# Earlier projections on TensorE and ScalarE ahead of the bias-tile turn, and a reordered MoE routing section on VectorE

A Trainium2 kernel in raw Bass, reviewed for correctness before it was run.

## The reference

~~~python
import math
import jax
import jax.numpy as jnp
from jax import lax
import numpy as np
D_MODEL = 1024
BATCH = 1
SEQ = 256
DEPTH = 1
NORM_EPS = 1e-5
ATT_HEAD_DIM = 128
ATT_HEADS_PER_GROUP = 4
DILATED_GROUPS = ((128, 1), (512, 4), (2048, 16))
N_ATT_GROUPS = len(DILATED_GROUPS)
N_ATT_HEADS = N_ATT_GROUPS * ATT_HEADS_PER_GROUP
ATT_OUT_WIDTH = ATT_HEADS_PER_GROUP * ATT_HEAD_DIM
REL_BUCKETS = 32
REL_MAX_DIST = 2048
RET_HEADS = 4
RET_DK = 128
RET_DV = 256
RET_CHUNK = 128
ROPE_BASE = 10000.0
PROJ_SPLITS = (
    N_ATT_HEADS * ATT_HEAD_DIM, N_ATT_HEADS * ATT_HEAD_DIM, N_ATT_HEADS * ATT_HEAD_DIM,
    RET_HEADS * RET_DK, RET_HEADS * RET_DK,
    RET_HEADS * RET_DV, RET_HEADS * RET_DV,
    D_MODEL, D_MODEL,
)
PROJ_WIDTH = sum(PROJ_SPLITS)
PROJ_OFFSETS = tuple(int(v) for v in np.cumsum(PROJ_SPLITS)[:-1])
N_EXPERTS = 32
TOP_K = 4
D_EXPERT = 1024
SWIGLU_LIMIT = 7.0
SWIGLU_ALPHA = 1.702
MOE_BLOCK = 256
kernel_name = "hybrid_dilated_retention_moe_block"
def rmsnorm(x, g):
    xf = x.astype(jnp.float32)
    y = xf * lax.rsqrt(jnp.mean(xf * xf, axis=-1, keepdims=True) + NORM_EPS)
    return (y * g.astype(jnp.float32)).astype(x.dtype)
def t5_bucket(dist):
    max_exact = REL_BUCKETS // 2
    d_f = jnp.maximum(dist, 1).astype(jnp.float32)
    large = max_exact + (jnp.log(d_f / max_exact) / math.log(REL_MAX_DIST / max_exact)
                         * (REL_BUCKETS - max_exact)).astype(jnp.int32)
    large = jnp.minimum(large, REL_BUCKETS - 1)
    return jnp.where(dist < max_exact, dist, large)
def dilated_window_attention(q, k, v, rel_bias, dilation, n_steps):
    B, S, H, E = q.shape
    L = S // dilation
    nb = -(-L // n_steps)
    Lp = nb * n_steps
    def to_blocks(t):
        t = t.reshape(B, L, dilation, H, E).transpose(0, 2, 1, 3, 4)
        t = jnp.pad(t, ((0, 0), (0, 0), (0, Lp - L), (0, 0), (0, 0)))
        return t.reshape(B, dilation, nb, n_steps, H, E)
    def with_prev(t):
        prev = jnp.pad(t, ((0, 0), (0, 0), (1, 0), (0, 0), (0, 0), (0, 0)))[:, :, :-1]
        return jnp.concatenate([prev, t], axis=3)
    qb = to_blocks(q)
    kw = with_prev(to_blocks(k))
    vw = with_prev(to_blocks(v))
    qi = jnp.arange(n_steps)[:, None]
    kj = jnp.arange(2 * n_steps)[None, :]
    step_dist = qi + n_steps - kj
    band = (step_dist >= 0) & (step_dist <= n_steps)
    key_step = jnp.arange(nb)[:, None] * n_steps + kj - n_steps
    valid = band[None] & (key_step >= 0)[:, None, :]
    bias = rel_bias[t5_bucket(jnp.maximum(step_dist, 0) * dilation)]
    bias = bias.astype(jnp.float32).transpose(2, 0, 1)
    scale = E ** -0.5
    logits = jnp.einsum('brnqhe,brnkhe->brnhqk', qb, kw).astype(jnp.float32) * scale + bias
    logits = jnp.where(valid[None, None, :, None], logits, -jnp.inf)
    m = jnp.max(logits, axis=-1, keepdims=True)
    p = jnp.exp(logits - m)
    denom = jnp.sum(p, axis=-1)
    o = jnp.einsum('brnhqk,brnkhe->brnqhe', p, vw.astype(jnp.float32))
    o = o / denom.transpose(0, 1, 2, 4, 3)[..., None]
    lse = (m[..., 0] + jnp.log(denom)).transpose(0, 1, 2, 4, 3)
    o = o.reshape(B, dilation, Lp, H, E)[:, :, :L].transpose(0, 2, 1, 3, 4).reshape(B, S, H, E)
    lse = lse.reshape(B, dilation, Lp, H)[:, :, :L].transpose(0, 2, 1, 3).reshape(B, S, H)
    return o, lse
def rotary(t):
    S, E = t.shape[1], t.shape[-1]
    inv = ROPE_BASE ** (-jnp.arange(0, E, 2, dtype=jnp.float32) / E)
    ang = jnp.arange(S, dtype=jnp.float32)[:, None] * inv[None]
    cos = jnp.cos(ang)[None, :, None, :]
    sin = jnp.sin(ang)[None, :, None, :]
    tf = t.astype(jnp.float32)
    t1, t2 = tf[..., 0::2], tf[..., 1::2]
    return jnp.stack([t1 * cos - t2 * sin, t1 * sin + t2 * cos], axis=-1).reshape(t.shape)
def retention_chunkwise(q, k, v):
    B, S, H, dk = q.shape
    dv = v.shape[-1]
    C = RET_CHUNK
    nc = S // C
    log_g = jnp.log(1.0 - 2.0 ** (-5.0 - jnp.arange(H, dtype=jnp.float32)))
    idx = jnp.arange(C, dtype=jnp.float32)
    diff = idx[:, None] - idx[None, :]
    decay = jnp.where(diff >= 0, jnp.exp(jnp.maximum(diff, 0.0)[None] * log_g[:, None, None]), 0.0)
    xi = jnp.exp((idx + 1.0)[:, None] * log_g[None])
    zeta = jnp.exp((C - 1.0 - idx)[:, None] * log_g[None])
    g_chunk = jnp.exp(C * log_g)
    qc = q.reshape(B, nc, C, H, dk)
    kc = k.reshape(B, nc, C, H, dk)
    vc = v.reshape(B, nc, C, H, dv)
    scores = jnp.einsum('bnihd,bnjhd->bnhij', qc, kc) * decay
    inner = jnp.einsum('bnhij,bnjhe->bnihe', scores, vc)
    def step(R, xs):
        q_n, k_n, v_n = xs
        cross = jnp.einsum('bihd,bhde->bihe', q_n, R) * xi[None, :, :, None]
        R = R * g_chunk[None, :, None, None] + jnp.einsum('bjhd,bjhe->bhde', k_n * zeta[None, :, :, None], v_n)
        return R, cross
    R0 = jnp.zeros((B, H, dk, dv), jnp.float32)
    _, cross = lax.scan(step, R0, (qc.transpose(1, 0, 2, 3, 4), kc.transpose(1, 0, 2, 3, 4),
                                   vc.transpose(1, 0, 2, 3, 4)))
    cross = cross.transpose(1, 0, 2, 3, 4)
    return (inner + cross).reshape(B, S, H, dv)
def moe_ffn(h, w_router, b_router, w1, b1, w2, b2):
    B, S, D = h.shape
    T = B * S
    M = MOE_BLOCK
    F = D_EXPERT
    xt = h.reshape(T, D)
    logits = (xt @ w_router + b_router).astype(jnp.float32)
    top_vals, top_idx = lax.top_k(logits, TOP_K)
    gates = jax.nn.softmax(top_vals, axis=-1)
    A = T * TOP_K
    e_flat = top_idx.reshape(A)
    tok_flat = jnp.broadcast_to(jnp.arange(T, dtype=jnp.int32)[:, None], (T, TOP_K)).reshape(A)
    w_flat = gates.reshape(A)
    order = jnp.argsort(e_flat)
    e_sorted = e_flat[order]
    tok_sorted = tok_flat[order]
    w_sorted = w_flat[order]
    counts = jnp.bincount(e_flat, length=N_EXPERTS)
    padded = ((counts + M - 1) // M) * M
    start = jnp.cumsum(counts) - counts
    pend = jnp.cumsum(padded)
    pstart = pend - padded
    pos = pstart[e_sorted] + jnp.arange(A) - start[e_sorted]
    nblk = -(-A // M) + N_EXPERTS
    P = nblk * M
    buf_tok = jnp.full((P,), T, jnp.int32).at[pos].set(tok_sorted)
    buf_w = jnp.zeros((P,), jnp.float32).at[pos].set(w_sorted)
    blk_expert = jnp.minimum(jnp.searchsorted(pend, jnp.arange(nblk) * M, side='right'), N_EXPERTS - 1)
    x_pad = jnp.concatenate([xt, jnp.zeros((1, D), xt.dtype)], axis=0)
    def expert_block(args):
        tok, e = args
        xb = x_pad[tok]
        gu = xb @ w1[e] + b1[e]
        gate = jnp.minimum(gu[:, :F], SWIGLU_LIMIT)
        up = jnp.clip(gu[:, F:], -SWIGLU_LIMIT, SWIGLU_LIMIT)
        act = (up + 1.0) * gate * jax.nn.sigmoid(SWIGLU_ALPHA * gate)
        return act @ w2[e] + b2[e]
    yb = lax.map(expert_block, (buf_tok.reshape(nblk, M), blk_expert))
    y = yb.reshape(P, D) * buf_w[:, None].astype(yb.dtype)
    out = jnp.zeros((T + 1, D), yb.dtype).at[buf_tok].add(y)[:T]
    return out.reshape(B, S, D).astype(h.dtype)
def setup_inputs(seed: int = 0) -> dict:
    key = jax.random.key(seed)
    ks = jax.random.split(key, 16)
    D = D_MODEL
    nrm = jax.random.normal
    ret_w = RET_HEADS * RET_DV
    return {
        "x": nrm(ks[0], (BATCH, SEQ, D), jnp.float32),
        "norm_mix_g": 1.0 + 0.02 * nrm(ks[1], (DEPTH, D), jnp.float32),
        "w_in": nrm(ks[2], (DEPTH, D, PROJ_WIDTH), jnp.float32) * D ** -0.5,
        "rel_bias": 0.5 * nrm(ks[3], (REL_BUCKETS, N_ATT_HEADS), jnp.float32),
        "w_att_branch": nrm(ks[4], (DEPTH, ATT_OUT_WIDTH, D), jnp.float32) * ATT_OUT_WIDTH ** -0.5,
        "w_ret_branch": nrm(ks[5], (DEPTH, ret_w, D), jnp.float32) * ret_w ** -0.5,
        "w_out": nrm(ks[6], (DEPTH, D, D), jnp.float32) * D ** -0.5,
        "norm_ffn_g": 1.0 + 0.02 * nrm(ks[7], (DEPTH, D), jnp.float32),
        "w_router": nrm(ks[8], (DEPTH, D, N_EXPERTS), jnp.float32) * D ** -0.5,
        "b_router": 0.01 * nrm(ks[9], (DEPTH, N_EXPERTS), jnp.float32),
        "w1": nrm(ks[10], (DEPTH, N_EXPERTS, D, 2 * D_EXPERT), jnp.float32) * D ** -0.5,
        "b1": 0.01 * nrm(ks[11], (DEPTH, N_EXPERTS, 2 * D_EXPERT), jnp.float32),
        "w2": nrm(ks[12], (DEPTH, N_EXPERTS, D_EXPERT, D), jnp.float32) * D_EXPERT ** -0.5,
        "b2": 0.01 * nrm(ks[13], (DEPTH, N_EXPERTS, D), jnp.float32),
        "norm_final_g": 1.0 + 0.02 * nrm(ks[14], (D,), jnp.float32),
    }
def reference(x, norm_mix_g, w_in, rel_bias, w_att_branch, w_ret_branch, w_out, norm_ffn_g,
              w_router, b_router, w1, b1, w2, b2, norm_final_g):
    B, S, D = x.shape
    for layer in range(DEPTH):
        h = rmsnorm(x, norm_mix_g[layer])
        proj = h @ w_in[layer]
        q_a, k_a, v_a, q_r, k_r, v_r, g_r, gate_a, gate_r = jnp.split(proj, PROJ_OFFSETS, axis=-1)
        q_a = q_a.reshape(B, S, N_ATT_HEADS, ATT_HEAD_DIM)
        k_a = k_a.reshape(B, S, N_ATT_HEADS, ATT_HEAD_DIM)
        v_a = v_a.reshape(B, S, N_ATT_HEADS, ATT_HEAD_DIM)
        outs, lses = [], []
        for g, (window, dilation) in enumerate(DILATED_GROUPS):
            hs = slice(g * ATT_HEADS_PER_GROUP, (g + 1) * ATT_HEADS_PER_GROUP)
            o_g, lse_g = dilated_window_attention(q_a[:, :, hs], k_a[:, :, hs], v_a[:, :, hs],
                                                  rel_bias[:, hs], dilation, window // dilation)
            outs.append(o_g)
            lses.append(lse_g)
        wts = jax.nn.softmax(jnp.stack(lses, axis=0), axis=0)
        att = jnp.sum(wts[..., None] * jnp.stack(outs, axis=0), axis=0)
        att = att.reshape(B, S, ATT_OUT_WIDTH).astype(x.dtype)
        q_r = rotary(q_r.reshape(B, S, RET_HEADS, RET_DK))
        k_r = rotary(k_r.reshape(B, S, RET_HEADS, RET_DK)) * RET_DK ** -0.5
        v_r = v_r.reshape(B, S, RET_HEADS, RET_DV).astype(jnp.float32)
        ret = retention_chunkwise(q_r, k_r, v_r)
        mu = jnp.mean(ret, axis=-1, keepdims=True)
        var = jnp.mean(jnp.square(ret - mu), axis=-1, keepdims=True)
        ret = (ret - mu) * lax.rsqrt(var + NORM_EPS)
        ret = (jax.nn.silu(g_r.astype(jnp.float32)) * ret.reshape(B, S, RET_HEADS * RET_DV)).astype(x.dtype)
        merged = (jax.nn.sigmoid(gate_a) * (att @ w_att_branch[layer])
                  + jax.nn.sigmoid(gate_r) * (ret @ w_ret_branch[layer]))
        x = x + merged @ w_out[layer]
        hf = rmsnorm(x, norm_ffn_g[layer])
        x = x + moe_ffn(hf, w_router[layer], b_router[layer], w1[layer], b1[layer], w2[layer], b2[layer])
    return rmsnorm(x, norm_final_g)
_drawn_inputs = setup_inputs
def setup_inputs(seed=0):
    import zlib
    import numpy as np
    out = dict(_drawn_inputs(seed))
    spreads = {}
    factors = {'b1': 8.0, 'b2': 8.0, 'norm_final_g': 2.874}
    for name, (base, spread) in spreads.items():
        noise = np.random.default_rng([zlib.crc32(name.encode()), seed]).standard_normal(out[name].shape)
        drawn = base * np.exp(spread * noise) if base else spread * noise
        out[name] = jnp.asarray(drawn.astype(out[name].dtype))
    for name, factor in factors.items():
        out[name] = (out[name] * factor).astype(out[name].dtype)
    return out
~~~

## The kernel before

This version passed the check below.

Parts that the change does not touch are left out, as marked.

~~~python
from contextlib import ExitStack
import numpy as np
import concourse.bass as bass
from concourse import mybir
ALU = mybir.AluOpType
ACT = mybir.ActivationFunctionType
AX = mybir.AxisListType
F32 = mybir.dt.float32
BF16 = mybir.dt.bfloat16
I32 = mybir.dt.int32
U32 = mybir.dt.uint32
P = 128
D = 1024
T = 256
KC = D // P
TT = T // P
EPS = 1e-5
HALF = 512
SLOTS = 4
GROUPS = 3
N_ATT_HEADS = SLOTS * GROUPS
WINDOWS = ((128, 1), (512, 4), (2048, 16))
ATT_SCALE = 128.0 ** -0.5
REL_BUCKETS, REL_MAX_DIST = 32, 2048
MASKED = -1.0e30
RH = 4
DV = 256
N_EXP = 32
TOP_K = 4
F = 1024
CAP = 64
FQ = F // P
LIMIT = 7.0
ALPHA = 1.702
MAX_EXTRA = 16
GROUP_COLS = [0, 512, 1024, 1536, 2048, 2560, 4608, 5120,
              3072, 3584, 4096, 5632, 6144, 6656, 7168,
              7680, 8192, 8704, 9216]
N_GROUPS = len(GROUP_COLS)
QK_GROUPS = 8
W_BUFS = 4
def host_constants():
# ... lines 43 to 59 left out
    slot = np.tile(np.arange(CAP, dtype=f), (P, 2))
# ... lines 61 to 68 left out
    bucket = np.where(d < exact, np.maximum(d, 0), np.minimum(large, REL_BUCKETS - 1))
    onehot = (np.arange(REL_BUCKETS)[:, None] == bucket[None]).astype(f)
    mask = np.zeros((N_ATT_HEADS, 384), f)
    for g, (window, dilation) in enumerate(WINDOWS):
        seen = (d >= 0) & (d % dilation == 0) & (d <= window)
        mask[g * SLOTS:(g + 1) * SLOTS] = np.where(seen, 0.0, MASKED)
    item = np.tile((P - np.arange(P, dtype=f)), (1, 1))
    e_of = np.tile(np.arange(N_EXP, dtype=f), (P, 1))
    return {"c_early": early, "c_lasting": lasting, "c_decay": decay, "c_onehot": onehot,
            "c_mask": mask, "c_item": item, "c_expert": e_of}
def hybrid_block_kernel(nc, x_in, g_mix, w_in, rel_bias, w_att, w_ret, w_out, g_ffn, w_router, b_router,
                        w1, b1, w2, b2, g_final, c_early, c_lasting, c_decay, c_onehot, c_mask, c_item,
                        c_expert, out):
    with ExitStack() as ctx:
        def sb(name, shape, dt=F32):
            return ctx.enter_context(nc.sbuf_tensor(name, shape, dt))
        def sem(name):
            return ctx.enter_context(nc.semaphore(name))
        ps = ctx.enter_context(nc.psum_tensor("ps", [P, 8, HALF], F32))
# ... lines 88 to 97 left out
        A_QK = sb("A_QK", [P, 8192 + 2048])
        A_W = sb("A_W", [P, 8192])
        A_PT = sb("A_PT", [P, 2304])
        gr = sb("gr", [P, TT, D])
        attT = sb("attT", [P, SLOTS, T])
        gain = sb("gain", [P, D])
        lasting = sb("lasting", [P, 4 * P + CAP])
        before_bf = sb("before_bf", [P, P], BF16)
        ones_bf = sb("ones_bf", [P, P], BF16)
        wr_sb = sb("wr_sb", [P, KC, N_EXP])
        br_sb = sb("br_sb", [P, N_EXP])
        item_sb = sb("item_sb", [1, P])
        expert_sb = sb("expert_sb", [P, N_EXP])
        g_col = sb("g_col", [P, KC])
        zeros_bf = sb("zeros_bf", [P, HALF], BF16)
        small = sb("small", [P, 192])
        ident = lasting[:, 0:P]
        slot_ids = lasting[:, 3 * P:4 * P]
        first_row = lasting[:, 4 * P:4 * P + CAP]
        qk = A_QK[:, 0:8192].rearrange("p (g c t) -> p g c t", g=QK_GROUPS, c=4)
        early = A_QK[:, 8192:8192 + 768]
# ... lines 119 to 145 left out
        rest = A_W[:, 2048:4096].rearrange("p (t d) -> p t d", t=TT)
        posm = A_QK[:, 8192:8448].rearrange("p (t c) -> p t c", t=TT)
        gates = A_QK[:, 8448:8704].rearrange("p (t c) -> p t c", t=TT)
        top = A_QK[:, 8704:8960]
        b1_row = A_W[:, 0:2048]
        XT = A_W[:, 2048:2560].rearrange("p (k s) -> p k s", k=KC)
# ... lines 152 to 158 left out
        s_w = A_W[:, 6144:6400].rearrange("p (t s) -> p t s", t=TT)
        s_one = A_W[:, 6400:6464].bitcast(BF16).rearrange("p (t s) -> p t s", t=TT)
        b2_row = A_W[:, 6464:7488]
        lists = A_W[0:1, 7744:7872]
        list_i = lists.bitcast(I32)
        mask_f = A_W[:, 4608:4672].rearrange("p (t e) -> p t e", t=TT)
        mask_bf = sb("mask_bf", [P, TT, N_EXP], BF16)
        scratch = nc.dram_tensor("bias_scratch", (N_ATT_HEADS, 384), F32, kind="Internal").ap()
        ssq, rstd = small[:, 0:2], small[:, 2:4]
# ... lines 168 to 229 left out
        s_tke = sem("gate_exps_done")
        s_mask = sem("routing_masks_ready")
        s_pos = sem("positions_done")
        s_table = sem("routing_tables_ready")
        s_zero = sem("zeros_ready")
# ... lines 235 to 240 left out
        class Steps:
            def __init__(self, name):
# ... lines 243 to 248 left out
                self.w2_used = sem(f"{name}_w2_used")
                self.slots = sem(f"{name}_slots_ready")
                self.wslots = sem(f"{name}_gated_slots_ready")
                self.gathered = sem(f"{name}_gathered")
# ... lines 253 to 264 left out
        def load_w1(sp, s, e, k):
            sp.dma_start(w1_ring[:, k, :], w1[bass.ds(e, 1), k * P:(k + 1) * P, :].rearrange("e p n -> p (e n)"))\
                .then_inc(s.w1[k], 16)
        def load_w2(sp, s, e, j):
            src = w2[bass.ds(e, 1), 2 * j * P:(2 * j + 2) * P, :].rearrange("e (q p) n -> p (e q) n", p=P)
            sp.dma_start(w2_ring[:, 2 * j:2 * j + 2, :], src).then_inc(s.w2[j], 16)
        def load_b1(sp, s, e):
            sp.dma_start(b1_row[0:1, :], b1[bass.ds(e, 1), :]).then_inc(s.b1, 16)
        def load_b2(sp, s, e):
            sp.dma_start(b2_row[0:1, :], b2[bass.ds(e, 1), :]).then_inc(s.b2, 16)
        block = ctx.enter_context(nc.Block())
        @block.sync
        def _(sp):
            for t in range(TT):
                sp.dma_start(xb[:, t, :], x_in[t * P:(t + 1) * P, :]).then_inc(s_x[t], 16)
            sp.dma_start(gain[:, :], bass.AP(g_mix.tensor, 0, [[0, P], [1, D]])).then_inc(s_gain, 16)
            sp.dma_start(lasting[:, :], c_lasting).then_inc(s_last, 16)
            def load_win(g):
# ... lines 283 to 321 left out
            load_b2(sp, main, 0)
            with sp.Fori(1, N_EXP) as e:
                sp.wait_ge(main.b1_used, e)
                load_b1(sp, main, e)
# ... lines 326 to 328 left out
                for j in range(FQ // 2):
# ... lines 330 to 332 left out
                    load_w2(sp, main, e, j)
            sp.wait_ge(main.w1_used, N_EXP * KC)
            sp.wait_ge(main.w2_used, N_EXP * (FQ // 2))
            sp.wait_ge(s_table, 1)
            n = sp.value_load(list_i[0:1, 0:1], min_val=0, max_val=MAX_EXTRA)
            with sp.If(n > 0):
                with sp.Fori(0, n) as i:
                    sp.wait_ge(s_scattered, i + N_EXP + 1)
                    e = sp.value_load(list_i[0:1, bass.ds(i + 32, 1)], min_val=0, max_val=N_EXP - 1)
                    load_b1(sp, extra, e)
                    load_b2(sp, extra, e)
# ... lines 344 to 352 left out
        def _(pool):
# ... lines 354 to 356 left out
            pool.dma_start(toep_up.rearrange("p (h c) -> p h c", h=N_ATT_HEADS),
                           bass.AP(scratch.tensor, 0, [[1, P], [384, N_ATT_HEADS], [1, T]])).then_inc(s_toep, 16)
            pool.wait_ge(s_last, 16)
            pool.tensor_copy(before_bf[:, :], lasting[:, P:2 * P]).then_inc(s_bf, 1)
# ... lines 361 to 368 left out
        def _(act):
            def store_projection(g):
                b = 2 * (g % 2)
                act.wait_ge(s_proj, g + 1)
# ... lines 373 to 378 left out
                elif g < 15:
                    if g == 13:
                        act.wait_ge(s_pt, SLOTS * GROUPS)
                    act.activation(gr[:, :, (g - 13) * HALF:(g - 12) * HALF], ps[:, b:b + 2, :], ACT.Silu).then_inc(s_proje, 1)
                else:
                    to = (gateA, gateR)[(g - 15) // 2][:, 4 * ((g - 15) % 2):4 * ((g - 15) % 2) + 4, :]
                    act.activation(to.rearrange("p c t -> p (c t)"), bank(b, 2), ACT.Sigmoid).then_inc(s_proje, 1)
            for t in range(TT):
                act.wait_ge(s_x[t], 16)
                if t:
                    act.wait_ge(s_sq, t)
                act.activation(gr[:, 0, :], xb[:, t, :], ACT.Square, accum_out=ssq[:, t:t + 1]).then_inc(s_sq, 1)
            act.wait_ge(s_ms, 1)
            act.activation(rstd, rstd, ACT.Sqrt).then_inc(s_root, 1)
            act.wait_ge(s_h, TT)
            act.dma_start(gain[:, :], bass.AP(g_ffn.tensor, 0, [[0, P], [1, D]])).then_inc(s_gain, 16)
            store_projection(0)
            act.dma_start(decay, c_decay.rearrange("p (h i) -> p h i", h=RH)).then_inc(s_decay, 16)
            act.dma_start(wr_sb[:, :, :], w_router.rearrange("(k p) e -> p k e", p=P)).then_inc(s_small, 16)
            act.dma_start(br_sb[:, :], bass.AP(b_router.tensor, 0, [[0, P], [1, N_EXP]])).then_inc(s_small, 16)
            act.dma_start(item_sb[:, :], c_item).then_inc(s_small, 16)
            act.dma_start(expert_sb[:, :], c_expert).then_inc(s_small, 16)
            with nc.allow_non_contiguous_dma(reason="1024 words, off the critical path"):
                act.dma_start(g_col[:, :], g_ffn.rearrange("(k p) -> p k", p=P)).then_inc(s_small, 16)
            store_projection(1)
            for n in range(6):
                act.wait_ge(s_flip, n + 1)
                act.activation(toep[:, 2 * n:2 * n + 2, :].rearrange("p h c -> p (h c)"), bank(4 + n % 4), ACT.Copy)\
                    .then_inc(s_flipe, 1)
            def exps(s):
                act.wait_ge(s_max, s + 1)
                act.activation(probs[:, s % 2, :, 0:P], probs[:, s % 2, :, 0:P], ACT.Exp,
                               bias=negmax[:, 2 * s:2 * s + 1], accum_out=denom[:, 2 * s:2 * s + 1]).then_inc(s_exp, 1)
                act.activation(probs[:, s % 2, :, P:384], probs[:, s % 2, :, P:384], ACT.Exp,
                               bias=negmax[:, 2 * s + 1:2 * s + 2],
                               accum_out=denom[:, 2 * s + 1:2 * s + 2]).then_inc(s_exp, 1)
            def store_pt(s):
                for g in range(GROUPS):
                    act.wait_ge(s_pt, GROUPS * s + g + 1)
                    if s >= 2:
                        act.wait_ge(s_pv, s - 1)
                    act.activation(ptb[:, s % 2, g, :], ps[:, 4 + g, 0:384], ACT.Copy).then_inc(s_pte, 1)
            for g in range(2, 10):
                store_projection(g)
            exps(0)
            for s in range(SLOTS):
                store_projection(10 + s)
                store_pt(s)
                if s + 1 < SLOTS:
                    exps(s + 1)
            store_projection(14)
            act.wait_ge(s_rv, 1)
            act.activation(rrstd, rrstd, ACT.Sqrt).then_inc(s_rr, 1)
            store_projection(15)
            store_projection(16)
            for b in range(4):
                act.wait_ge(s_rt, b + 1)
                act.activation(retT[:, 2 * b:2 * b + 2, :].rearrange("p c t -> p (c t)"), bank(4 + b), ACT.Copy)\
                    .then_inc(s_rte, 1)
            store_projection(17)
            store_projection(18)
            for t in range(TT):
                act.wait_ge(s_x2, t + 1)
                if t:
                    act.wait_ge(s_sq, TT + t)
                act.activation(junk, xb[:, t, :], ACT.Square, accum_out=ssq[:, t:t + 1]).then_inc(s_sq, 1)
            act.wait_ge(s_ms, 2)
# ... lines 446 to 453 left out
            for t in range(TT):
                act.wait_ge(s_tk, t + 1)
                act.activation(top[:, t * 64 + 16:t * 64 + 20], top[:, t * 64:t * 64 + 4], ACT.Exp,
                               bias=top[:, t * 64 + 24:t * 64 + 25],
                               accum_out=top[:, t * 64 + 25:t * 64 + 26]).then_inc(s_tke, 1)
            act.wait_ge(s_h, 2 * TT)
            act.dma_start(gain[:, :], bass.AP(g_final.tensor, 0, [[0, P], [1, D]])).then_inc(s_gain, 16)
            def store_x(s, i):
                act.wait_ge(s.gathered, i + 1)
# ... lines 463 to 469 left out
            store_x(main, 0)
            with act.Fori(0, N_EXP) as i:
                sigmoid(main, i)
                store_x(main, i + 1)
# ... lines 474 to 489 left out
        def _(pe):
# ... lines 491 to 500 left out
            def turn_bias_tiles():
                pe.wait_ge(s_early, 16)
                pe.wait_ge(s_toep, 16)
                for n in range(6):
                    if n >= 4:
                        pe.wait_ge(s_flipe, n - 3)
                    pe.matmul(bank(4 + n % 4), flip, toep_up[:, n * HALF:(n + 1) * HALF], start=True, stop=True)\
                        .then_inc(s_flip, 1)
            def project(g):
                w, b = win[g % W_BUFS], 2 * (g % 2)
                pe.wait_ge(s_win[g % W_BUFS], 32 * (g // W_BUFS + 1))
# ... lines 512 to 569 left out
                pe.wait_ge(s_rotd, 4)
                pe.wait_ge(s_pte, GROUPS * SLOTS)
                for h in range(RH):
                    if h == 3:
                        pe.wait_ge(s_pve, 3)
                    pe.matmul(ps[:, 4 + h, 0:T], qk[:, 7, h, 0:P], qk[:, 6, h, :], start=True, stop=True)
                    pe.matmul(ps[:, 4 + h, T:384], qk[:, 7, h, P:T], qk[:, 6, h, P:T], start=True, stop=True)\
                        .then_inc(s_rs, 1)
            def ret_out():
                pe.wait_ge(s_rse, RH)
                pe.wait_ge(s_proje, 13)
                for t in range(TT):
                    if t == 1:
                        pe.wait_ge(s_pve, 4)
                    for h in range(RH):
                        o = psf[:, (4 + 2 * t) * HALF + h * DV:(4 + 2 * t) * HALF + (h + 1) * DV]
                        mm = pe.matmul(o, st[:, h, t * P:(t + 1) * P], vR[:, 0, h * DV:(h + 1) * DV],
                                       start=True, stop=(t == 0))
                        if t == 1:
                            mm = pe.matmul(o, st[:, h, T:384], vR[:, 1, h * DV:(h + 1) * DV], start=False, stop=True)
                    mm.then_inc(s_ro, 1)
            project(0)
            pe.wait_ge(s_biasin, 48)
            pe.matmul(ps[0:N_ATT_HEADS, 7, 0:384], rel_sb, onehot_sb, start=True, stop=True).then_inc(s_tabp, 1)
            project(1)
            turn_bias_tiles()
            for g in range(2, 9):
                project(g)
            rotate_pairs()
            project(9)
            scores(0)
            for s in range(SLOTS):
                project(10 + s)
                transpose_probs(s)
                if s >= 1:
                    attend(s - 1)
                if s + 1 < SLOTS:
                    scores(s + 1)
            ret_scores()
            project(14)
            attend(SLOTS - 1)
            ret_out()
            project(15)
            project(16)
            pe.wait_ge(s_rg, 2)
            transposes(gr, 4, s_rt)
            project(17)
            project(18)
            pe.wait_ge(s_watt, 16)
            pe.wait_ge(s_pve, SLOTS)
            pe.wait_ge(s_wret, 32)
# ... lines 621 to 652 left out
            for t in range(TT):
                for k in range(KC):
                    mm = pe.matmul(ps[:, 4, t * N_EXP:(t + 1) * N_EXP], xT[:, k, t * P:(t + 1) * P], wr_sb[:, k, :],
                                   start=(k == 0), stop=(k == KC - 1))
            mm.then_inc(s_lg, 1)
            pe.wait_ge(s_bf, 3)
            pe.wait_ge(s_mask, TT)
            pe.matmul(ps[:, 5, 0:32], before_bf[:, :], mask_bf[:, 0, :], start=True, stop=True)
            pe.matmul(ps[:, 5, 32:64], before_bf[:, :], mask_bf[:, 1, :], start=True, stop=False)
            pe.matmul(ps[:, 5, 32:64], ones_bf[:, :], mask_bf[:, 0, :], start=False, stop=True)
            pe.matmul(ps[:, 5, 64:96], ones_bf[:, :], mask_bf[:, 0, :], start=True, stop=False)
            pe.matmul(ps[:, 5, 64:96], ones_bf[:, :], mask_bf[:, 1, :], start=False, stop=True).then_inc(s_pos, 1)
            def gather(s, i):
                pe.wait_ge(s.slots, i + 1)
                for k in range(KC):
                    for part in range(3):
                        for t in range(TT):
                            mm = pe.matmul(ps[:, 6, k * CAP:(k + 1) * CAP], xs[:, part, t, k * P:(k + 1) * P],
                                           s_one[:, t, :], start=(part == 0 and t == 0), stop=(part == 2 and t == 1))
                mm.then_inc(s.gathered, 1)
            def hidden(s, i):
                pe.wait_ge(s.b1, i * 16 + 16)
                pe.wait_ge(s.x, i + 1)
                for c in range(4):
                    o = ps[CAP * (c % 2):CAP * (c % 2) + CAP, 4 + c // 2, :]
                    mm = pe.matmul(o, first_row, b1_row[:, c * HALF:(c + 1) * HALF], start=True, stop=False)
                mm.then_inc(s.b1_used, 1)
                for k in range(KC):
                    pe.wait_ge(s.w1[k], i * 16 + 16)
                    for c in range(4):
                        o = ps[CAP * (c % 2):CAP * (c % 2) + CAP, 4 + c // 2, :]
                        mm = pe.matmul(o, XT[:, k, :], w1_ring[:, k, c * HALF:(c + 1) * HALF],
                                       start=False, stop=(k == KC - 1))
# ... lines 686 to 692 left out
            def project_down(s, i):
# ... lines 694 to 696 left out
                for c in range(2):
                    pe.matmul(ps[CAP * c:CAP * c + CAP, 7, :], first_row, b2_row[:, c * HALF:(c + 1) * HALF],
                              start=True, stop=False)
                for n, q in enumerate((0, 1, 2, 3, 4, 5, 6, 7)):
                    if q % 2 == 0:
                        pe.wait_ge(s.w2[q // 2], i * 16 + 16)
                    for c in range(2):
                        lhs = actT[:, (q % 4) * P + (q // 4) * CAP:(q % 4) * P + (q // 4) * CAP + CAP]
                        mm = pe.matmul(ps[CAP * c:CAP * c + CAP, 7, :], lhs, w2_ring[:, q, c * HALF:(c + 1) * HALF],
                                       start=False, stop=(n == FQ - 1))
                    if q % 2:
# ... lines 708 to 724 left out
            for b in range(4):
                pe.matmul(bank(b), ones_bf[:, :], zeros_bf[:, :], start=True, stop=True)
            with pe.Fori(0, N_EXP) as i:
                hidden(main, i)
                pe.wait_ge(main.swe, i + 1)
# ... lines 730 to 734 left out
                transpose_slots(main, i)
            scatter(main, N_EXP)
            pe.wait_ge(s_table, 1)
            n = pe.value_load(list_i[0:1, 0:1], min_val=0, max_val=MAX_EXTRA)
# ... lines 739 to 747 left out
        def _(dve):
# ... lines 749 to 753 left out
            def root_mean_square(n):
                dve.wait_ge(s_sq, n * TT)
                dve.tensor_scalar(rstd, ssq, 1.0 / D, EPS, ALU.mult, ALU.add).then_inc(s_ms, 1)
                dve.wait_ge(s_root, n)
                link(dve.reciprocal(rstd, rstd))
            root_mean_square(1)
            dve.wait_ge(s_gain, 16)
            for t in range(TT):
                dve.scalar_tensor_tensor(xb[:, t, :], xb[:, t, :], rstd[:, t:t + 1], gain[:, :],
                                         ALU.mult, ALU.mult).then_inc(s_h, 1)
            for b in range(4):
                dve.wait_ge(s_ht, b + 1)
                dve.tensor_copy(hT[:, 2 * b:2 * b + 2, :].rearrange("p c t -> p (c t)"), bank(b)).then_inc(s_hte, 1)
            dve.wait_ge(s_tabp, 1)
            dve.tensor_tensor(tab_sb, ps[0:N_ATT_HEADS, 7, 0:384], mask_sb, ALU.add).then_inc(s_tabd, 1)
            dve.wait_ge(s_small, 80)
            for k in range(KC):
                dve.tensor_scalar(wr_sb[:, k, :], wr_sb[:, k, :], g_col[:, k:k + 1], None, ALU.mult).then_inc(s_wr, 1)
            cos4 = cosT.rearrange("p (a t) -> p a t", a=1).broadcast_to([P, 4, T])
            sin4 = sinT.rearrange("p (a t) -> p a t", a=1).broadcast_to([P, 4, T])
            rt4 = rtmp.rearrange("p (a t) -> p a t", a=4)
            for i in range(2):
                dve.wait_ge(s_rotm, i + 1)
                dve.tensor_tensor(rt4, bank(4 + 2 * i, 2).rearrange("p (a t) -> p a t", a=4), sin4, ALU.mult)\
                    .then_inc(s_rotd, 1)
                link(dve.tensor_tensor(qk[:, 6 + i, :, :], qk[:, 6 + i, :, :], cos4, ALU.mult))
                dve.wait_ge(s_rotd, 2 * i + 1)
                dve.tensor_tensor(qk[:, 6 + i, :, :], qk[:, 6 + i, :, :], rt4, ALU.add).then_inc(s_rotd, 1)
                dve.wait_ge(s_rotd, 2 * i + 2)
            dve.wait_ge(s_flipe, 6)
            def store_scores(s):
# ... lines 785 to 790 left out
                b = s % 2
                dve.scalar_tensor_tensor(probs[:, b, :, P:384], p3, ATT_SCALE, heads, ALU.mult, ALU.add)
                link(dve.scalar_tensor_tensor(probs[:, b, :, 0:P], p2, ATT_SCALE, heads[:, :, P:T], ALU.mult, ALU.add))
                dve.tensor_reduce(maxes[:, 2 * s:2 * s + 1], probs[:, b, :, 0:P], AX.XY, ALU.max)
                link(dve.tensor_reduce(maxes[:, 2 * s + 1:2 * s + 2], probs[:, b, :, P:384], AX.XY, ALU.max))
                dve.tensor_scalar(negmax[:, 2 * s:2 * s + 2], maxes[:, 2 * s:2 * s + 2], -1.0, None, ALU.mult)\
                    .then_inc(s_max, 1)
            def softmax_scales(s):
                dve.wait_ge(s_exp, 2 * s + 2)
                link(dve.reciprocal(rden[:, 2 * s:2 * s + 2], denom[:, 2 * s:2 * s + 2]))
                for t in range(TT):
                    dve.tensor_scalar(diag[:, 2 * s + t, :], ident, rden[:, 2 * s + t:2 * s + t + 1], None, ALU.mult)\
                        .then_inc(s_diag, 1)
            def store_att(s):
# ... lines 805 to 814 left out
            for h in range(RH):
                dve.wait_ge(s_rs, h + 1)
                dve.tensor_tensor(st[:, h, 0:T], ps[:, 4 + h, 0:T], decay[:, h, :], ALU.mult)
                dve.tensor_tensor(st[:, h, T:384], ps[:, 4 + h, T:384], decay[:, h, 0:P], ALU.mult).then_inc(s_rse, 1)
            store_att(3)
            def ret_head(t, h):
# ... lines 821 to 828 left out
            link(last)
            dve.tensor_scalar(rrstd, mv[:, :, 1], EPS, None, ALU.add).then_inc(s_rv, 1)
            dve.wait_ge(s_rr, 1)
            link(dve.reciprocal(rrstd, rrstd))
            dve.wait_ge(s_proje, 15)
            for t in range(TT):
                for h in range(RH):
                    n = 4 * t + h
                    last = dve.tensor_scalar(gr[:, t, h * DV:(h + 1) * DV], gr[:, t, h * DV:(h + 1) * DV],
                                             rrstd[:, n:n + 1], None, ALU.mult)
                link(last)
                for h in range(RH):
                    n = 4 * t + h
                    last = dve.scalar_tensor_tensor(gr[:, t, h * DV:(h + 1) * DV], ret_head(t, h), mv[:, n, 0:1],
                                                    gr[:, t, h * DV:(h + 1) * DV], ALU.subtract, ALU.mult)
                last.then_inc(s_rg, 1)
            for j in range(4):
# ... lines 846 to 850 left out
                gg = gateR[:, 2 * j:2 * j + 2, :].rearrange("p c t -> p (c t)")
                dve.tensor_tensor(mg, bank(b), ga, ALU.mult)
                link(dve.tensor_tensor(gg, bank(b + 1), gg, ALU.mult))
                dve.tensor_tensor(mg, mg, gg, ALU.add).then_inc(s_mg, 1)
            for t in range(TT):
                dve.wait_ge(s_x[t], 32)
                dve.wait_ge(s_wo, t + 1)
                dve.tensor_tensor(xb[:, t, :], xb[:, t, :], bank(4 + 2 * t, 2), ALU.add).then_inc(s_x2, 1)
            for b in range(4):
                dve.wait_ge(s_xt, b + 1)
# ... lines 861 to 863 left out
            for t in range(TT):
                dve.scalar_tensor_tensor(xn[:, t, :], xb[:, t, :], rstd[:, t:t + 1], gain[:, :],
                                         ALU.mult, ALU.mult).then_inc(s_h, 1)
            for n in range(2):
                for t in range(TT):
                    dve.wait_ge(s_split, TT * n + t + 1)
                    dve.tensor_tensor(rest[:, t, :], rest[:, t, :] if n else xn[:, t, :], xs[:, n, t, :], ALU.subtract)\
                        .then_inc(s_rest, 1)
            dve.wait_ge(s_lg, 1)
            lg = [top[:, t * 64 + 32:t * 64 + 64] for t in range(TT)]
            for t in range(TT):
                last = dve.scalar_tensor_tensor(lg[t], ps[:, 4, t * N_EXP:(t + 1) * N_EXP], rstd[:, t:t + 1],
                                                br_sb[:, :], ALU.mult, ALU.add)
            link(last)
            for t in range(TT):
                last = dve.max(top[:, t * 64:t * 64 + 8], lg[t])
            link(last)
            for t in range(TT):
                dve.tensor_scalar(top[:, t * 64 + 24:t * 64 + 25], top[:, t * 64:t * 64 + 1], -1.0, None, ALU.mult)\
                    .then_inc(s_tk, 1)
                last = dve.max_index(top[:, t * 64 + 8:t * 64 + 16].bitcast(U32), top[:, t * 64:t * 64 + 8], lg[t])
            link(last)
            chosen = A_W[:, 4096:4096 + 2 * TT * TOP_K * N_EXP].rearrange("p (m t j e) -> p m t j e", m=2, t=TT, j=TOP_K)
            for t in range(TT):
                last = dve.tensor_copy(top[:, t * 64 + 20:t * 64 + 24], top[:, t * 64 + 8:t * 64 + 12].bitcast(U32))
            link(last)
            dve.wait_ge(s_tke, TT)
            for t in range(TT):
                last = dve.reciprocal(top[:, t * 64 + 26:t * 64 + 27], top[:, t * 64 + 25:t * 64 + 26])
            link(last)
            for t in range(TT):
                last = dve.tensor_scalar(top[:, t * 64 + 16:t * 64 + 20], top[:, t * 64 + 16:t * 64 + 20],
                                         top[:, t * 64 + 26:t * 64 + 27], None, ALU.mult)
            link(last)
            for t in range(TT):
                for j in range(TOP_K):
                    idx = top[:, t * 64 + 20 + j:t * 64 + 21 + j]
                    dve.tensor_scalar(chosen[:, 0, t, j, :], expert_sb[:, :], idx, None, ALU.is_equal)
                    last = dve.tensor_scalar(chosen[:, 1, t, j, :], expert_sb[:, :], idx,
                                             top[:, t * 64 + 16 + j:t * 64 + 17 + j], ALU.is_equal, ALU.mult)
            link(last)
            for t in range(TT):
                dve.tensor_reduce(gates[:, t, 0:N_EXP], chosen[:, 1, t, :, :].rearrange("p j e -> p e j"), AX.X, ALU.add)
                last = dve.tensor_reduce(mask_f[:, t, :], chosen[:, 0, t, :, :].rearrange("p j e -> p e j"), AX.X, ALU.add)
            link(last)
            for t in range(TT):
                dve.tensor_copy(mask_bf[:, t, :], mask_f[:, t, :]).then_inc(s_mask, 1)
            for b in range(1, 4):
                dve.tensor_copy(gates[:, :, b * N_EXP:(b + 1) * N_EXP], gates[:, :, 0:N_EXP])
            dve.wait_ge(s_pos, 1)
            for t in range(TT):
                last = dve.scalar_tensor_tensor(posm[:, t, 0:N_EXP], ps[:, 5, t * 32:(t + 1) * 32], 1.0, mask_f[:, t, :],
                                                ALU.add, ALU.mult)
            link(last)
            for b in (3, 2, 1):
                dve.tensor_scalar(posm[:, :, b * N_EXP:(b + 1) * N_EXP], posm[:, :, 0:N_EXP], -1.0 - b * CAP, None, ALU.add)
            link(dve.tensor_scalar(lists[0:1, 96:128], ps[0:1, 5, 64:96], 0.0, None, ALU.add))
            link(dve.tensor_scalar(posm[:, :, 0:N_EXP], posm[:, :, 0:N_EXP], -1.0, None, ALU.add))
            keys = top[0:1, 0:128]
            for b in range(4):
                last = dve.tensor_scalar(keys[:, b * N_EXP:(b + 1) * N_EXP], lists[0:1, 96:128],
                                         float(b * CAP) if b else 1.0e9, None, ALU.is_gt)
            link(last)
            link(dve.tensor_reduce(lists[0:1, 64:65], keys, AX.X, ALU.add))
            link(dve.tensor_copy(list_i[0:1, 0:1], lists[0:1, 64:65]))
            link(dve.tensor_tensor(keys, keys, item_sb[:, :], ALU.mult))
            link(dve.max(lists[0:1, 64:72], keys))
            link(dve.match_replace(keys, lists[0:1, 64:72], keys, 0.0))
            link(dve.max(lists[0:1, 72:80], keys))
            link(dve.tensor_scalar(lists[0:1, 64:80], lists[0:1, 64:80], -1.0, float(P), ALU.mult, ALU.add))
            link(dve.tensor_scalar(lists[0:1, 64:80], lists[0:1, 64:80], float(P - 1), None, ALU.min))
            dve.tensor_copy(list_i[0:1, 16:32], lists[0:1, 64:80])
            for b in range(1, 4):
                last = dve.tensor_scalar(lists[0:1, 80:96] if b == 1 else lists[0:1, 96 + 16 * (b - 2):112 + 16 * (b - 2)],
                                         lists[0:1, 64:80], float(b * N_EXP), -float(N_EXP), ALU.is_ge, ALU.mult)
            link(last)
            for b in range(3):
                link(dve.tensor_tensor(lists[0:1, 64:80], lists[0:1, 64:80], lists[0:1, 80 + 16 * b:96 + 16 * b], ALU.add))
            dve.tensor_copy(list_i[0:1, 32:48], lists[0:1, 64:80]).then_inc(s_table, 1)
            dve.wait_ge(s_table, 1)
            def slots(s, i, col):
                for t in range(TT):
                    last = dve.tensor_scalar(s_one[:, t, :], slot_ids[:, 0:CAP], posm[:, t, bass.ds(col, 1)], None,
                                             ALU.is_equal)
                last.then_inc(s.slots, 1)
            def gated_slots(s, i, col):
                for t in range(TT):
                    last = dve.tensor_scalar(s_w[:, t, :], slot_ids, posm[:, t, bass.ds(col, 1)],
                                             gates[:, t, bass.ds(col, 1)], ALU.is_equal, ALU.mult)
                last.then_inc(s.wslots, 1)
            def activate(s, i):
                dve.wait_ge(s.w1_used, i * KC + KC)
                dve.tensor_scalar(gl, bank(4), LIMIT, None, ALU.min).then_inc(s.g, 1)
                dve.tensor_scalar(ul, bank(5), LIMIT, -LIMIT, ALU.min, ALU.max).then_inc(s.chain, 1)
                dve.wait_ge(s.chain, i * 2 + 1)
                dve.wait_ge(s.g, i + 1)
                dve.scalar_tensor_tensor(ul, ul, 1.0, gl, ALU.add, ALU.mult).then_inc(s.chain, 1)
                dve.wait_ge(s.chain, i * 2 + 2)
                dve.wait_ge(s.sig, i + 1)
                dve.tensor_tensor(act_sb, ul, sg, ALU.mult).then_inc(s.act, 1)
            def store_act_high(s, i):
                dve.wait_ge(s.at, i * 2 + 2)
                dve.tensor_copy(actT[:, 256:512], ps[:, 7, 0:256]).then_inc(s.at_hi, 1)
            def store_y(s, i):
                dve.wait_ge(s.w2_used, i * (FQ // 2) + FQ // 2)
                dve.tensor_copy(y_sb, bank(7)).then_inc(s.ye, 1)
            def store_scatter(s, i):
                dve.wait_ge(s.sw, i + 1)
                dve.tensor_copy(sc_w[0:CAP, 0, :], ps[0:CAP, 6, 0:T])
                dve.tensor_copy(sc_w[CAP:P, 1, :], ps[CAP:P, 6, 0:T]).then_inc(s.swe, 1)
            slots(main, 0, 0)
            with dve.Fori(0, N_EXP) as i:
                dve.wait_ge(main.gathered, i + 1)
                slots(main, i + 1, i + 1)
                gated_slots(main, i, i)
                activate(main, i)
                store_act_high(main, i)
                store_y(main, i)
                store_scatter(main, i)
            dve.wait_ge(s_scattered, N_EXP + 1)
            n = dve.value_load(list_i[0:1, 0:1], min_val=0, max_val=MAX_EXTRA)
            with dve.If(n > 0):
                with dve.Fori(0, n) as i:
                    item = dve.value_load(list_i[0:1, bass.ds(i + 16, 1)], min_val=0, max_val=P - 1)
                    slots(extra, i, item)
                    gated_slots(extra, i, item)
                    activate(extra, i)
                    store_act_high(extra, i)
                    store_y(extra, i)
                    store_scatter(extra, i)
                dve.wait_ge(s_scattered, n + N_EXP + 1)
                dve.memset(lists[0:1, 64:65], 0.0)
            for t in range(TT):
                dve.tensor_tensor(xb[:, t, :], xb[:, t, :], bank(2 * t, 2), ALU.add).then_inc(s_x2, 1)
            root_mean_square(3)
            dve.wait_ge(s_gain, 48)
            for t in range(TT):
                dve.scalar_tensor_tensor(xb[:, t, :], xb[:, t, :], rstd[:, t:t + 1], gain[:, :],
                                         ALU.mult, ALU.mult).then_inc(s_fin, 1)
_INS = ["x", "norm_mix_g", "w_in", "rel_bias", "w_att_branch", "w_ret_branch", "w_out", "norm_ffn_g",
        "w_router", "b_router", "w1", "b1", "w2", "b2", "norm_final_g"]
def kernel(**inputs):
# ... lines 1006 to 1011 left out
    def declare(name, a):
        arrays[name] = a
        args.append(nc.dram_tensor(name, a.shape, _mybir.dt.from_np(a.dtype), kind="ExternalInput").ap())
# ... lines 1015 to 1021 left out
    args.append(nc.dram_tensor("out_0", (T, D), F32, kind="ExternalOutput").ap())
# ... lines 1023 to 1026 left out
~~~

## The change

The change fills idle time at two points. Projections 1 to 4 now run before the relative-bias tiles are turned, so TensorE does not stall on the DRAM round trip that builds `toep_up`. In the routing section, masks and positions are computed before the softmax gates, and the slots of expert 0 are published as soon as positions exist. The first gather can then overlap the gate and extra-list arithmetic.

~~~diff
--- before.py
+++ after.py
@@ -399,9 +399,10 @@
             act.dma_start(item_sb[:, :], c_item).then_inc(s_small, 16)
             act.dma_start(expert_sb[:, :], c_expert).then_inc(s_small, 16)
             with nc.allow_non_contiguous_dma(reason="1024 words, off the critical path"):
                 act.dma_start(g_col[:, :], g_ffn.rearrange("(k p) -> p k", p=P)).then_inc(s_small, 16)
-            store_projection(1)
+            for g in range(1, 5):
+                store_projection(g)
             for n in range(6):
                 act.wait_ge(s_flip, n + 1)
                 act.activation(toep[:, 2 * n:2 * n + 2, :].rearrange("p h c -> p (h c)"), bank(4 + n % 4), ACT.Copy)\
                     .then_inc(s_flipe, 1)
@@ -417,9 +418,9 @@
                     act.wait_ge(s_pt, GROUPS * s + g + 1)
                     if s >= 2:
                         act.wait_ge(s_pv, s - 1)
                     act.activation(ptb[:, s % 2, g, :], ps[:, 4 + g, 0:384], ACT.Copy).then_inc(s_pte, 1)
-            for g in range(2, 10):
+            for g in range(5, 10):
                 store_projection(g)
             exps(0)
             for s in range(SLOTS):
                 store_projection(10 + s)
@@ -590,11 +591,12 @@
                     mm.then_inc(s_ro, 1)
             project(0)
             pe.wait_ge(s_biasin, 48)
             pe.matmul(ps[0:N_ATT_HEADS, 7, 0:384], rel_sb, onehot_sb, start=True, stop=True).then_inc(s_tabp, 1)
-            project(1)
+            for g in range(1, 5):
+                project(g)
             turn_bias_tiles()
-            for g in range(2, 9):
+            for g in range(5, 9):
                 project(g)
             rotate_pairs()
             project(9)
             scores(0)
@@ -886,8 +888,34 @@
             chosen = A_W[:, 4096:4096 + 2 * TT * TOP_K * N_EXP].rearrange("p (m t j e) -> p m t j e", m=2, t=TT, j=TOP_K)
             for t in range(TT):
                 last = dve.tensor_copy(top[:, t * 64 + 20:t * 64 + 24], top[:, t * 64 + 8:t * 64 + 12].bitcast(U32))
             link(last)
+            for t in range(TT):
+                for j in range(TOP_K):
+                    last = dve.tensor_scalar(chosen[:, 0, t, j, :], expert_sb[:, :], top[:, t * 64 + 20 + j:t * 64 + 21 + j],
+                                             None, ALU.is_equal)
+            link(last)
+            for t in range(TT):
+                last = dve.tensor_reduce(mask_f[:, t, :], chosen[:, 0, t, :, :].rearrange("p j e -> p e j"), AX.X, ALU.add)
+            link(last)
+            for t in range(TT):
+                dve.tensor_copy(mask_bf[:, t, :], mask_f[:, t, :]).then_inc(s_mask, 1)
+            dve.wait_ge(s_pos, 1)
+            for t in range(TT):
+                last = dve.scalar_tensor_tensor(posm[:, t, 3 * N_EXP:], ps[:, 5, t * 32:(t + 1) * 32], 1.0,
+                                                mask_f[:, t, :], ALU.add, ALU.mult)
+            link(last)
+            for b in range(4):
+                last = dve.tensor_scalar(posm[:, :, b * N_EXP:(b + 1) * N_EXP], posm[:, :, 3 * N_EXP:], -1.0 - b * CAP,
+                                         None, ALU.add)
+            link(last)
+            def slots(s, i, col):
+                for t in range(TT):
+                    last = dve.tensor_scalar(s_one[:, t, :], slot_ids[:, 0:CAP], posm[:, t, bass.ds(col, 1)], None,
+                                             ALU.is_equal)
+                last.then_inc(s.slots, 1)
+            slots(main, 0, 0)
+            dve.tensor_scalar(lists[0:1, 96:128], ps[0:1, 5, 64:96], 0.0, None, ALU.add)
             dve.wait_ge(s_tke, TT)
             for t in range(TT):
                 last = dve.reciprocal(top[:, t * 64 + 26:t * 64 + 27], top[:, t * 64 + 25:t * 64 + 26])
             link(last)
@@ -896,30 +924,17 @@
                                          top[:, t * 64 + 26:t * 64 + 27], None, ALU.mult)
             link(last)
             for t in range(TT):
                 for j in range(TOP_K):
-                    idx = top[:, t * 64 + 20 + j:t * 64 + 21 + j]
-                    dve.tensor_scalar(chosen[:, 0, t, j, :], expert_sb[:, :], idx, None, ALU.is_equal)
-                    last = dve.tensor_scalar(chosen[:, 1, t, j, :], expert_sb[:, :], idx,
+                    last = dve.tensor_scalar(chosen[:, 1, t, j, :], expert_sb[:, :], top[:, t * 64 + 20 + j:t * 64 + 21 + j],
                                              top[:, t * 64 + 16 + j:t * 64 + 17 + j], ALU.is_equal, ALU.mult)
             link(last)
             for t in range(TT):
-                dve.tensor_reduce(gates[:, t, 0:N_EXP], chosen[:, 1, t, :, :].rearrange("p j e -> p e j"), AX.X, ALU.add)
-                last = dve.tensor_reduce(mask_f[:, t, :], chosen[:, 0, t, :, :].rearrange("p j e -> p e j"), AX.X, ALU.add)
-            link(last)
-            for t in range(TT):
-                dve.tensor_copy(mask_bf[:, t, :], mask_f[:, t, :]).then_inc(s_mask, 1)
+                last = dve.tensor_reduce(gates[:, t, 0:N_EXP], chosen[:, 1, t, :, :].rearrange("p j e -> p e j"), AX.X,
+                                         ALU.add)
+            link(last)
             for b in range(1, 4):
                 dve.tensor_copy(gates[:, :, b * N_EXP:(b + 1) * N_EXP], gates[:, :, 0:N_EXP])
-            dve.wait_ge(s_pos, 1)
-            for t in range(TT):
-                last = dve.scalar_tensor_tensor(posm[:, t, 0:N_EXP], ps[:, 5, t * 32:(t + 1) * 32], 1.0, mask_f[:, t, :],
-                                                ALU.add, ALU.mult)
-            link(last)
-            for b in (3, 2, 1):
-                dve.tensor_scalar(posm[:, :, b * N_EXP:(b + 1) * N_EXP], posm[:, :, 0:N_EXP], -1.0 - b * CAP, None, ALU.add)
-            link(dve.tensor_scalar(lists[0:1, 96:128], ps[0:1, 5, 64:96], 0.0, None, ALU.add))
-            link(dve.tensor_scalar(posm[:, :, 0:N_EXP], posm[:, :, 0:N_EXP], -1.0, None, ALU.add))
             keys = top[0:1, 0:128]
             for b in range(4):
                 last = dve.tensor_scalar(keys[:, b * N_EXP:(b + 1) * N_EXP], lists[0:1, 96:128],
                                          float(b * CAP) if b else 1.0e9, None, ALU.is_gt)
@@ -940,13 +955,8 @@
             for b in range(3):
                 link(dve.tensor_tensor(lists[0:1, 64:80], lists[0:1, 64:80], lists[0:1, 80 + 16 * b:96 + 16 * b], ALU.add))
             dve.tensor_copy(list_i[0:1, 32:48], lists[0:1, 64:80]).then_inc(s_table, 1)
             dve.wait_ge(s_table, 1)
-            def slots(s, i, col):
-                for t in range(TT):
-                    last = dve.tensor_scalar(s_one[:, t, :], slot_ids[:, 0:CAP], posm[:, t, bass.ds(col, 1)], None,
-                                             ALU.is_equal)
-                last.then_inc(s.slots, 1)
             def gated_slots(s, i, col):
                 for t in range(TT):
                     last = dve.tensor_scalar(s_w[:, t, :], slot_ids, posm[:, t, bass.ds(col, 1)],
                                              gates[:, t, bass.ds(col, 1)], ALU.is_equal, ALU.mult)
@@ -970,9 +980,8 @@
             def store_scatter(s, i):
                 dve.wait_ge(s.sw, i + 1)
                 dve.tensor_copy(sc_w[0:CAP, 0, :], ps[0:CAP, 6, 0:T])
                 dve.tensor_copy(sc_w[CAP:P, 1, :], ps[CAP:P, 6, 0:T]).then_inc(s.swe, 1)
-            slots(main, 0, 0)
             with dve.Fori(0, N_EXP) as i:
                 dve.wait_ge(main.gathered, i + 1)
                 slots(main, i + 1, i + 1)
                 gated_slots(main, i, i)
~~~

## The check

The check is the build for the chip, then a run in the instruction-level simulator with its race detector on. The run must end, and the outputs must be finite and agree with the reference within bounds. The ways it can end:

A. it passes
B. a data race: two accesses to the same memory (SBUF, PSUM or DRAM) that nothing orders, a PSUM bank conflict among them
C. a semaphore race: a wait that different increments can meet, or an increment or clear that is not ordered with a wait and can change what the wait sees
D. deadlock or hang: instructions wait on each other for ever, whether the build finds the cycle, the simulator stops, or the run times out
E. NaN or inf turns up in an output or on the way
F. wrong values: finite, but they differ from the reference by more than the check allows
G. a read of memory that was never written or still holds another tile's data, or an access out of bounds
H. the build refuses the kernel: no space, an operand or instruction that the hardware rules do not allow, or a check of the builder such as low-precision accumulation
I. the chip stops the program with an error

## The review, before the run

**Projection order.** TensorE now runs `project(0..4)`, the turn, then `project(5..8)`. ScalarE stores 0..4, copies the six turned banks, then stores 5..9.
- The sequences match. `store_projection(4)` needs `s_proj` at 5, which `project(4)` supplies before the turn. The turn's waits for `s_flipe` 1 and 2 come after that store, so there is no cycle.
- Projections use banks 0–3 and turned tiles use banks 4–7.
- `project(4)` needs a second fill of `win[0]`, which should depend only on `project(0)`.
- Aliasing is the open point, because the `toep_up` definition is not shown. It holds 12·256 = 3072 words, exactly three `qk` groups. Stopping at group 4 fits a placement over groups 5–7, whose stores still follow `s_flip` 6.

**Routing values.**
- `posm` block 3 first holds (position + 1)·mask. Blocks 0..3 then subtract 1 + 64b, with block 3 rewritten last and in place. This equals the old result.
- `s_mask` still gets 2 increments against `wait_ge(s_mask, TT)`. `s_pos` is waited on after them, so there is no deadlock.
- `chosen[:, 0]` and `chosen[:, 1]` are each linked before their reductions. `keys` overwrites `top` only after the gates have been reduced.
- The gate copies finish before `s_table`, ahead of any `gated_slots`.
- `main.slots` still receives one increment before the loop, so later counts are unchanged.

**What early `slots(main, 0, 0)` releases.** Formerly this call followed `dve.wait_ge(s_table, 1)`, so every routing read was complete before the increment. Now the increment of `main.slots` comes just after the `posm` link. It releases this chain:
1. `gather(main, 0)` waits for `slots` ≥ 1, writes bank 6 and increments `gathered`.
2. ScalarE's `store_x(main, 0)` copies bank 6 to `XT` and raises `s.x`.
3. `hidden(main, 0)` waits only for `s.b1` ≥ 16 and `s.x` ≥ 1 before its bias matmuls. For c = 2 it writes `ps[0:64, 5, :]` with `start=True`.

Bank 4 is safe, because its logits were read long before. `XT` overlays `rest`, but the VectorE uses of `rest` precede the increment. `s_one` at 6400:6464 overlaps no other visible buffer in use at that point.

Bank 5 is not safe. The VectorE instruction directly after `slots(main, 0, 0)` is `dve.tensor_scalar(lists[0:1, 96:128], ps[0:1, 5, 64:96], 0.0, None, ALU.add)`. It reads partition 0, columns 64–95 of bank 5, inside the region the c = 2 bias matmul overwrites.

The `slots` increment covers instructions up to itself and not this later read. No visible wait on the path to `hidden(main, 0)` depends on a VectorE increment after it. `s_table` is waited on by TensorE only after the whole expert loop, and `wslots` matters only in `transpose_slots`. The b1 load comes from the sync queue and has no visible reason to wait for the table.

In time the read probably wins, since TensorE must first issue 8·3·2 = 48 gather matmuls and wait for ScalarE. The values would then be correct. However, no semaphore orders the pair, and the Trainium skill's PSUM page requires accesses by two engines to one bank and quadrant to be guarded. A detector based on ordering should report it. Placing the read before `slots` would close it.

**Second doubtful place.** `gather` reads all three parts of `xs`. VectorE itself waits only for `s_split` up to 4, while the third part brings it to 6. The old order reached that part through `wait_ge(s_tke, TT)`, since ScalarE does the splits before the exponentials. That wait now follows `slots`. Safety rests on an unshown TensorE wait for `s_split`.

**Least trusted place:** the `lists[0:1, 96:128]` read of bank 5 after the expert 0 slots are published.

Chances: A 17%, B 75%, C 1%, D 2%, E 1%, F 2%, G 1%, H 1%, I 0%.

Forecast: B

## The result

The version failed with a data race.

~~~text
PsumBankConflict: PSUM bank conflict (core 0): PE WRITE(ps) and the earlier DVE READ(ps) both use PSUM bank 5, partitions 0-31, and nothing orders them: the earlier instruction is DVE instruction #158 and engine PE is only synchronized with DVE instructions through #157. Two engines may not access one 2048-byte PSUM bank within the same 32-partition quadrant at the same time, reads included and whether or not their bytes overlap (here partitions 0-0 on DVE and 0-63 on PE): the bank is one single-ported RAM per partition and the hardware does not arbitrate. On trn2 the NEFF runs to completion and NRT reports TRAINIUM_NC_ERROR_TYPE_PSUM_COLLISION (NRT_EXEC_COMPLETED_WITH_ERR, code 1004), a colliding read can return corrupted data and a colliding Activation or DVE write is mostly dropped; measured for every pairing of a PE write, an Activation read or write and a DVE read or write in one block, clean across quadrants and across banks. Order the two with a semaphore wait, or put them on different banks. (neuron-cc's scheduler fences such pairs, in a pass concourse does not run; Tile serializes the accesses to each PSUM bank.)
Prior Instruction I-2137 : DVE TensorScalarPtr out=[dt.float32@A_W_set+7840:[[8192, 1], [1, 32]]] in=[dt.float32@ps_set+2624:[[4096, 1], [1, 32]], 0] op0=AluOpType.add reverse0=False op1=AluOpType.bypass reverse1=False apply_transpose=False is_tensor_scalar_addr=False is_scalar_tensor_tensor=False is_tensor_tensor_scan=False negate_second_output=False 
Current Instruction I-1576 :  PE Matmult out=[dt.float32@ps_set+2560:[[4096, 64], [1, 512]]] in=[dt.float32@A_W_set+1024:[[8192, 128], [1, 512]], dt.float32@lasting_set+512:[[576, 128], [1, 64]]] start_tensor_calc=True stop_tensor_calc=False tile_size=(128, 64) tile_position=(0, 0) 
~~~

## The repair

A later version passed the same check. Against the failing version:

~~~diff
--- before.py
+++ after.py
@@ -907,20 +907,20 @@
             for b in range(4):
                 last = dve.tensor_scalar(posm[:, :, b * N_EXP:(b + 1) * N_EXP], posm[:, :, 3 * N_EXP:], -1.0 - b * CAP,
                                          None, ALU.add)
             link(last)
             def slots(s, i, col):
                 for t in range(TT):
                     last = dve.tensor_scalar(s_one[:, t, :], slot_ids[:, 0:CAP], posm[:, t, bass.ds(col, 1)], None,
                                              ALU.is_equal)
                 last.then_inc(s.slots, 1)
+            dve.tensor_scalar(lists[0:1, 96:128], ps[0:1, 5, 64:96], 0.0, None, ALU.add)
             slots(main, 0, 0)
-            dve.tensor_scalar(lists[0:1, 96:128], ps[0:1, 5, 64:96], 0.0, None, ALU.add)
             dve.wait_ge(s_tke, TT)
             for t in range(TT):
                 last = dve.reciprocal(top[:, t * 64 + 26:t * 64 + 27], top[:, t * 64 + 25:t * 64 + 26])
             link(last)
             for t in range(TT):
                 last = dve.tensor_scalar(top[:, t * 64 + 16:t * 64 + 20], top[:, t * 64 + 16:t * 64 + 20],
                                          top[:, t * 64 + 26:t * 64 + 27], None, ALU.mult)
             link(last)
             for t in range(TT):
~~~

## Why

**The fault.** The change calls `slots(main, 0, 0)` as soon as `posm` exists. The last read of the routing counts stays on the next line:

`dve.tensor_scalar(lists[0:1, 96:128], ps[0:1, 5, 64:96], 0.0, None, ALU.add)`

Before the change, that read came long before `dve.wait_ge(s_table, 1)`, and `slots(main, 0, 0)` came after the wait. Any work released by the first `slots` increment was therefore ordered after the read.

**How the message comes about.** The addresses identify both instructions.
- VectorE reads `ps_set+2624`. Bank 5 starts at 5·512 = 2560, so this is column 64, for 32 columns on partition 0. It writes `A_W_set+7840`, which is 7744 + 96, or `lists[0:1, 96:128]`.
- TensorE writes `ps_set+2560` on 64 partitions by 512 columns. Its inputs are `lasting_set+512`, which is `first_row`, and `A_W_set+1024`, which is `b1_row` from column 2·512. With `start_tensor_calc=True`, this is the c = 2 bias matmul in `hidden`.

It is the first trip of the `main` loop. A second trip waits for `s.x` at 2, which depends on a second gather and a second `slots` increment. VectorE issues that increment only after its `s_table` wait, so after the read. The `extra` loop runs after TensorE's own `pe.wait_ge(s_table, 1)`.

On the first trip the chain is as follows.
1. `last.then_inc(s.slots, 1)` releases `gather(main, 0)`.
2. `gather` raises `s.gathered`, and ScalarE's `store_x` follows.
3. `pe.wait_ge(s.x, i + 1)` passes, and the matmul writes bank 5.

This chain carries VectorE's progress only up to the increment. The tool says so: the read is instruction #158, and PE is synchronized "through #157". Those numbers fit adjacent lines, with #157 as the incrementing half of `slots`.

The tool calls the read "the earlier instruction", so in that run the read came first. The fault is the missing order, not a wrong value seen in the run. The bytes do overlap, since partition 0, columns 64–95, lies inside the matmul's output.

**The repair.** It moves that one read above `slots(main, 0, 0)` and does nothing else. The read then precedes the increment in VectorE's own order, so the same chain covers it with no new semaphore. This is a cure: bank 5 has no VectorE routing read left when the slots are published. It costs one 32-element instruction before the first gather.

The move of the `def slots` block, the new `posm` arithmetic, the later gates and the reordered projections are untouched by the repair. The repaired version passed with them, so they did not cause this failure.

**Not settled.** The increment of `s.x` and the call of `gather(main, 0)` are in lines left out. The tool's synchronization count supports the chain without showing those lines. The line that makes `gather` safe against the third part of `xs` is also not shown, though the repaired version passed without a change there.

## On a chip

The pair is unguarded on a chip as well: the Trainium skill's "PSUM — Partial Sum Buffer" page says two engines in one bank and quadrant at once end in a collision error and can spoil the read. By the code, a read that came after the matmul would fetch its output instead of counts. Also by the code, 48 gather matmuls and ScalarE's `store_x` stand between the increment and the write, while the read is the very next VectorE instruction, so an actual overlap looks unlikely. No chip run is shown.

## The review in hindsight

The review chose B and named the exact pair. The deciding step was to ask what the moved increment releases and to follow it across three engines to `ps[0:64, 5, :]`. It then looked at what VectorE still had to do after that increment: "The `slots` increment covers instructions up to itself and not this later read."

It kept timing apart from ordering, noting that the read probably wins and that a detector should still report it. The run bears this out, since the tool lists the read as the earlier access. Its proposed fix, "Placing the read before `slots` would close it", is the repair that passed.

One small overstatement is that ScalarE "raises `s.x`" was given as fact although the increment lies in lines left out. Its second doubt, about `xs`, was left open. The repaired version passed with that part unchanged, so the detector found no race there.

## What to carry to other kernels

When a semaphore increment is moved earlier, list every instruction that used to stand before it and now stands after it. For each, ask whether work released by the increment can touch the same SBUF bytes or the same PSUM bank and quadrant, following the chain through every engine until something waits on a later increment. An increment does not vouch for its own engine's later instructions, and a likely win in time is not an order. Here the cure was to put the last read of the buffer ahead of the increment.
